# Order of the sum-of-squares column matmuls and their waits in the final norm's half-wise tail on the tensor engine

A Trainium2 kernel in raw Bass, reviewed for correctness before it was run.

## The reference

~~~python
import jax, jax.numpy as jnp
from jax import lax
import numpy as np
D_MODEL = 1024
BATCH = 1
SEQ = 512
DEPTH = 2
DEC_BATCH = 1
DEC_SEQ = 64
PAST_LEN = 128
CHUNK = 64
N_MIXERS = 2
N_POOL_LAYERS = (DEPTH + 1) // N_MIXERS
N_MLSTM_LAYERS = DEPTH // N_MIXERS
POOL_WINDOWS = (2, 4, 8, 16)
POOL_GROUPS = len(POOL_WINDOWS)
POOL_GROUP_WIDTH = D_MODEL // POOL_GROUPS
POOL_HIST = max(POOL_WINDOWS) - 1
MLSTM_HEADS = 4
MLSTM_DQK = D_MODEL // (2 * MLSTM_HEADS)
MLSTM_DV = D_MODEL // MLSTM_HEADS
MLSTM_QK = MLSTM_HEADS * MLSTM_DQK
MLSTM_V = MLSTM_HEADS * MLSTM_DV
MLSTM_IN = 2 * MLSTM_QK + 2 * MLSTM_V + 2 * MLSTM_HEADS
D_FF = 2816
EPS = 1e-6
kernel_name = 'pool_mlstm_macaron_stream_step'
def _rmsnorm(x, g):
    x32 = x.astype(jnp.float32)
    y = x32 * lax.rsqrt(jnp.mean(x32 * x32, axis=-1, keepdims=True) + EPS) * g.astype(jnp.float32)
    return y.astype(x.dtype)
def _swiglu(u, w_in, w_out):
    h = u @ w_in
    a, b = h[..., :D_FF], h[..., D_FF:]
    return (jax.nn.silu(a) * b) @ w_out
def _pool_mixer(u, hist, pos0, w_pool, b_pool, scale):
    B, S, _ = u.shape
    ext = jnp.concatenate([hist.astype(u.dtype), u], axis=1)
    ext32 = ext.astype(jnp.float32)
    csum = jnp.pad(jnp.cumsum(ext32, axis=1), ((0, 0), (1, 0), (0, 0)))
    pos = pos0 + jnp.arange(S)
    hi = csum[:, POOL_HIST + 1:POOL_HIST + 1 + S]
    means = []
    for g, w in enumerate(POOL_WINDOWS):
        c = slice(g * POOL_GROUP_WIDTH, (g + 1) * POOL_GROUP_WIDTH)
        lo = csum[:, POOL_HIST + 1 - w:POOL_HIST + 1 - w + S, c]
        cnt = jnp.minimum(pos + 1, w).astype(jnp.float32)
        means.append((hi[..., c] - lo) / cnt[None, :, None])
    d = jnp.concatenate(means, axis=-1) - ext32[:, POOL_HIST:]
    d = d.reshape(B, S, POOL_GROUPS, POOL_GROUP_WIDTH)
    y = jnp.einsum('bsgc,gce->bsge', d, w_pool.astype(jnp.float32)).reshape(B, S, D_MODEL)
    y = (y + b_pool.astype(jnp.float32)) * scale.astype(jnp.float32)
    return y.astype(u.dtype), ext[:, -POOL_HIST:]
def _mlstm_cell(q, k, v, log_i, log_f, C0, n0, m0):
    B, S, H, _ = q.shape
    L = min(CHUNK, S)
    NC = S // L
    def blocks(a):
        a = a.reshape((B, NC, L, H) + a.shape[3:])
        return jnp.moveaxis(a, (1, 3), (0, 2))
    causal = jnp.tril(jnp.ones((L, L), dtype=bool))
    def step(carry, xs):
        C, n, m = carry
        qc, kc, vc, ic, fc = xs
        b = jnp.cumsum(fc, axis=-1)
        log_d = jnp.where(causal, b[..., :, None] - b[..., None, :] + ic[..., None, :], -jnp.inf)
        log_state = b + m[..., None]
        m_t = jnp.maximum(jnp.max(log_d, axis=-1), log_state)
        w_intra = jnp.exp(log_d - m_t[..., None])
        w_state = jnp.exp(log_state - m_t)
        s = jnp.einsum('bhtd,bhsd->bhts', qc, kc) * w_intra
        num = jnp.einsum('bhts,bhsv->bhtv', s, vc) + w_state[..., None] * jnp.einsum('bhvd,bhtd->bhtv', C, qc)
        den = jnp.sum(s, axis=-1) + w_state * jnp.einsum('bhd,bhtd->bht', n, qc)
        h = num / jnp.maximum(jnp.abs(den), jnp.exp(-m_t))[..., None]
        m_new = m_t[..., -1]
        w_carry = jnp.exp(b[..., -1] + m - m_new)
        w_write = jnp.exp(b[..., -1:] - b + ic - m_new[..., None])
        C_new = w_carry[..., None, None] * C + jnp.einsum('bhsv,bhsd->bhvd', vc * w_write[..., None], kc)
        n_new = w_carry[..., None] * n + jnp.einsum('bhs,bhsd->bhd', w_write, kc)
        return (C_new, n_new, m_new), h
    init = (C0.astype(jnp.float32), n0.astype(jnp.float32), m0.astype(jnp.float32))
    xs = (blocks(q), blocks(k), blocks(v), blocks(log_i), blocks(log_f))
    (C, n, m), h = lax.scan(step, init, xs)
    h = jnp.moveaxis(h, (0, 2), (1, 3)).reshape(B, S, H, MLSTM_DV)
    return h, (C, n, m)
def _mlstm_mixer(u, C0, n0, m0, w_in, b_i, b_f, g_norm, w_out):
    B, S, _ = u.shape
    p = u @ w_in
    o0 = 2 * MLSTM_QK + MLSTM_V
    g0 = o0 + MLSTM_V
    q = p[..., :MLSTM_QK].astype(jnp.float32).reshape(B, S, MLSTM_HEADS, MLSTM_DQK) * (MLSTM_DQK ** -0.5)
    k = p[..., MLSTM_QK:2 * MLSTM_QK].astype(jnp.float32).reshape(B, S, MLSTM_HEADS, MLSTM_DQK)
    v = p[..., 2 * MLSTM_QK:o0].astype(jnp.float32).reshape(B, S, MLSTM_HEADS, MLSTM_DV)
    o = p[..., o0:g0].astype(jnp.float32)
    log_i = p[..., g0:g0 + MLSTM_HEADS].astype(jnp.float32) + b_i.astype(jnp.float32)
    log_f = jax.nn.log_sigmoid(p[..., g0 + MLSTM_HEADS:].astype(jnp.float32) + b_f.astype(jnp.float32))
    h, state = _mlstm_cell(q, k, v, log_i, log_f, C0, n0, m0)
    h = h * lax.rsqrt(jnp.mean(h * h, axis=-1, keepdims=True) + EPS)
    h = h.reshape(B, S, MLSTM_V) * g_norm.astype(jnp.float32)
    y = (jax.nn.sigmoid(o) * h).astype(u.dtype) @ w_out
    return y, state
def _trunk(x, pool_hist, mC, mn, mm, pos0, norm_ffn1, ffn1_w_in, ffn1_w_out, norm_mix, pool_w, pool_b,
           pool_scale, mlstm_w_in, mlstm_b_i, mlstm_b_f, mlstm_norm, mlstm_w_out, norm_ffn2, ffn2_w_in,
           ffn2_w_out, norm_final):
    pool_new, C_new, n_new, m_new = [], [], [], []
    for i in range(DEPTH):
        j = i // N_MIXERS
        x = x + 0.5 * _swiglu(_rmsnorm(x, norm_ffn1[i]), ffn1_w_in[i], ffn1_w_out[i])
        u = _rmsnorm(x, norm_mix[i])
        if i % N_MIXERS == 0:
            y, hist = _pool_mixer(u, pool_hist[j], pos0, pool_w[j], pool_b[j], pool_scale[j])
            pool_new.append(hist.astype(pool_hist.dtype))
        else:
            y, (C, n, m) = _mlstm_mixer(u, mC[j], mn[j], mm[j], mlstm_w_in[j], mlstm_b_i[j], mlstm_b_f[j],
                                        mlstm_norm[j], mlstm_w_out[j])
            C_new.append(C.astype(mC.dtype))
            n_new.append(n.astype(mn.dtype))
            m_new.append(m.astype(mm.dtype))
        x = x + y
        x = x + 0.5 * _swiglu(_rmsnorm(x, norm_ffn2[i]), ffn2_w_in[i], ffn2_w_out[i])
    return _rmsnorm(x, norm_final), jnp.stack(pool_new), jnp.stack(C_new), jnp.stack(n_new), jnp.stack(m_new)
def setup_inputs(seed: int = 0) -> dict:
    key = jax.random.key(seed)
    ks = jax.random.split(key, 24)
    f32 = jnp.float32
    def nrm(k, shape, scale):
        return jax.random.normal(k, shape, f32) * scale
    b_f = jnp.broadcast_to(jnp.linspace(3.0, 6.0, MLSTM_HEADS, dtype=f32), (N_MLSTM_LAYERS, MLSTM_HEADS))
    return {
        'x_prompt': nrm(ks[0], (BATCH, SEQ, D_MODEL), 1.0),
        'x_sample': nrm(ks[1], (DEC_BATCH, DEC_SEQ, D_MODEL), 1.0),
        'state_pool': nrm(ks[2], (N_POOL_LAYERS, DEC_BATCH, POOL_HIST, D_MODEL), 1.0),
        'state_mlstm_C': nrm(ks[3], (N_MLSTM_LAYERS, DEC_BATCH, MLSTM_HEADS, MLSTM_DV, MLSTM_DQK), 0.1),
        'state_mlstm_n': nrm(ks[4], (N_MLSTM_LAYERS, DEC_BATCH, MLSTM_HEADS, MLSTM_DQK), 0.1),
        'state_mlstm_m': nrm(ks[5], (N_MLSTM_LAYERS, DEC_BATCH, MLSTM_HEADS), 0.5),
        'norm_ffn1': 1.0 + nrm(ks[6], (DEPTH, D_MODEL), 0.05),
        'ffn1_w_in': nrm(ks[7], (DEPTH, D_MODEL, 2 * D_FF), D_MODEL ** -0.5),
        'ffn1_w_out': nrm(ks[8], (DEPTH, D_FF, D_MODEL), D_FF ** -0.5),
        'norm_mix': 1.0 + nrm(ks[9], (DEPTH, D_MODEL), 0.05),
        'pool_w': nrm(ks[10], (N_POOL_LAYERS, POOL_GROUPS, POOL_GROUP_WIDTH, POOL_GROUP_WIDTH), POOL_GROUP_WIDTH ** -0.5),
        'pool_b': nrm(ks[11], (N_POOL_LAYERS, D_MODEL), 0.02),
        'pool_scale': 1.0 + nrm(ks[12], (N_POOL_LAYERS, D_MODEL), 0.1),
        'mlstm_w_in': nrm(ks[13], (N_MLSTM_LAYERS, D_MODEL, MLSTM_IN), D_MODEL ** -0.5),
        'mlstm_b_i': nrm(ks[14], (N_MLSTM_LAYERS, MLSTM_HEADS), 0.1),
        'mlstm_b_f': b_f + nrm(ks[15], (N_MLSTM_LAYERS, MLSTM_HEADS), 0.1),
        'mlstm_norm': 1.0 + nrm(ks[16], (N_MLSTM_LAYERS, MLSTM_V), 0.05),
        'mlstm_w_out': nrm(ks[17], (N_MLSTM_LAYERS, MLSTM_V, D_MODEL), MLSTM_V ** -0.5),
        'norm_ffn2': 1.0 + nrm(ks[18], (DEPTH, D_MODEL), 0.05),
        'ffn2_w_in': nrm(ks[19], (DEPTH, D_MODEL, 2 * D_FF), D_MODEL ** -0.5),
        'ffn2_w_out': nrm(ks[20], (DEPTH, D_FF, D_MODEL), D_FF ** -0.5),
        'norm_final': 1.0 + nrm(ks[21], (D_MODEL,), 0.05),
    }
def reference(x_prompt, x_sample, state_pool, state_mlstm_C, state_mlstm_n, state_mlstm_m, norm_ffn1,
              ffn1_w_in, ffn1_w_out, norm_mix, pool_w, pool_b, pool_scale, mlstm_w_in, mlstm_b_i, mlstm_b_f,
              mlstm_norm, mlstm_w_out, norm_ffn2, ffn2_w_in, ffn2_w_out, norm_final):
    weights = (norm_ffn1, ffn1_w_in, ffn1_w_out, norm_mix, pool_w, pool_b, pool_scale, mlstm_w_in, mlstm_b_i,
               mlstm_b_f, mlstm_norm, mlstm_w_out, norm_ffn2, ffn2_w_in, ffn2_w_out, norm_final)
    B = x_prompt.shape[0]
    zero_pool = jnp.zeros((N_POOL_LAYERS, B, POOL_HIST, D_MODEL), state_pool.dtype)
    zero_C = jnp.zeros((N_MLSTM_LAYERS, B, MLSTM_HEADS, MLSTM_DV, MLSTM_DQK), state_mlstm_C.dtype)
    zero_n = jnp.zeros((N_MLSTM_LAYERS, B, MLSTM_HEADS, MLSTM_DQK), state_mlstm_n.dtype)
    zero_m = jnp.zeros((N_MLSTM_LAYERS, B, MLSTM_HEADS), state_mlstm_m.dtype)
    y_prompt, pool_p, C_p, n_p, m_p = _trunk(x_prompt, zero_pool, zero_C, zero_n, zero_m, 0, *weights)
    y_sample, pool_s, C_s, n_s, m_s = _trunk(x_sample, state_pool, state_mlstm_C, state_mlstm_n,
                                             state_mlstm_m, PAST_LEN, *weights)
    return (y_prompt, y_sample, pool_p, C_p, n_p, m_p, pool_s, C_s, n_s, m_s)
_drawn_inputs = setup_inputs
def setup_inputs(seed=0):
    import zlib
    import numpy as np
    out = dict(_drawn_inputs(seed))
    spreads = {}
    factors = {'state_mlstm_n': 8.0, 'state_mlstm_m': 8.0, 'mlstm_norm': 3.12}
    for name, (base, spread) in spreads.items():
        noise = np.random.default_rng([zlib.crc32(name.encode()), seed]).standard_normal(out[name].shape)
        drawn = base * np.exp(spread * noise) if base else spread * noise
        out[name] = __import__('jax').numpy.asarray(drawn.astype(out[name].dtype))
    for name, factor in factors.items():
        out[name] = (out[name] * factor).astype(out[name].dtype)
    return out
~~~

## The kernel before

This version passed the check below.

Parts that the change does not touch are left out, as marked.

~~~python
import concourse.bass as bass
from concourse import mybir
P = 128
D_MODEL = 1024
DT = D_MODEL // P
KP = DT // 2
SEQ, DEC_SEQ = 512, 64
TOK = SEQ + DEC_SEQ
HALF = TOK // 2
D_FF = 2816
FT = D_FF // P
PAIRS = FT // 2
HIST = 15
GROUPS = 4
U_STRIDE = (TOK + HIST + 15) // 16 * 16
IN, NEXT, START, LAST, BAND = 0, 128, 128 + HIST, 128 + 2 * HIST, 128 + 2 * HIST + DEC_SEQ
HEADS = 4
DV = 256
C_ROW = (HEADS * (DV + 1) * 4 + 31) // 32 * 32
CH = 128
NB = SEQ // CH + 1
EPS = 1e-6
N_PROJ = 3 * DT
ENTRY = 4 * P
RING = 8
OUT_UNIT = (6, 5)
PIECES = ("nB11", "T1", "nB21", "nB22", "nT3", "T2", "nT4")
MOVING = {"M1": "nB11", "M2": "nB21", "M3": "nB22", "M4": "nT4", "M5": "T1", "M6": "T2", "M7": "nT3"}
# ... lines 29 to 40 left out
COLD, WARM = product_orders()
def order_of(f, ph):
    return COLD if f < 2 and ph == 0 else WARM
ROOT_AT = (6, 6, 4, 4)
TURN_ROOT_AT = ((8, 9, 10, 11), (8, 9, 10, 11), (5, 6, 7, 8), (5, 6, 7, 8))
PARTS = ((0, 2), (2, 4), (4, 7))
# ... lines 47 to 99 left out
AT, KEYS, PLACE, LEAVES, RAW_AFTER, SLOT, TURN = unit_tables()
U_POOL, U_M, U_MOUT, U_END = AT["pool", 0], AT["gates",], AT["mout", 0], len(KEYS)
def encoder_step(nc, a):
    F32, F32R = mybir.dt.float32, mybir.dt.float32r
    ALU, ACT = mybir.AluOpType, mybir.ActivationFunctionType
# ... lines 105 to 135 left out
    tmp = sb("tmp", [P, 2, TOK], at=rows_at)
    sumsq, sq = sb("sumsq", [P, TOK], at=rows_at + 2 * TOK * 4), sb("sq", [P, TOK], at=rows_at + 3 * TOK * 4)
    side_at = region(7 * HALF * 4)
    side = sb("side", [P, 7, HALF], at=side_at)
# ... lines 140 to 152 left out
    pool_bs = sb("pool_bs", [P, DT])
    mean_w = sb("mean_w", [P, P])
    warm = sb("warm", [P, 1])
    rms_col = sb("rms_col", [P, 40])
# ... lines 157 to 201 left out
    ps = nc.alloc_psum_tensor("ps", [P, 8, 512], F32)
# ... lines 203 to 239 left out
    h_hi_ready, h_ready = sem("h_hi_ready"), sem("h_ready")
    sq_step, sumsq_ready = sem("sq_step"), sem("sumsq_ready")
    sq_last, sumsq_full, sq8_made = sem("sq_last"), sem("sumsq_full"), sem("sq8_made")
    hist_psum, hist_root, hist_rms = sem("hist_psum"), sem("hist_root"), sem("hist_rms")
# ... lines 244 to 257 left out
    N_POOL, N_MIX, N_FINAL = 1, 4, 6
    THIRD = HALF // 3
    SQ_FINAL = (2 * DT - 4) + 3 * (2 * DT - 2)
    GROUPS_OUT = (((0, 4), (4, 8)), ((0, 3), (3, 6), (6, 8)))
    SUM_TURN = {N_POOL: 1, 3: 2, N_MIX: 3, 5: 4, N_FINAL: 5}
    def even_stage(f, kp):
        if f is ffn_b and kp >= 2:
            return halves((xt if kp == 2 else sq)[:, :])
        return stage(f, kp)[:, 0:2, :]
    def stage(f, kp):
# ... lines 268 to 284 left out
    out_psum, out_read = sem("out_psum"), sem("out_read")
    act_order, squares = sem("act_order"), sem("squares")
    var_ready, root_done, scale_ready, h_scaled = (
        sem("var_ready"), sem("root_done"), sem("scale_ready"), sem("h_scaled"))
    og_ready, u_free = sem("og_ready"), sem("u_free")
    y_psum, y_read, y_hi, y_lo = sem("y_psum"), sem("y_read"), sem("y_hi"), sem("y_lo")
    out_ready, x_scaled = sem("out_ready"), sem("x_scaled")
    half_out, half_added, half_squared = sem("half_out"), sem("half_added"), sem("half_squared")
    half_mean, half_root, half_diag, half_spread = (
        sem("half_mean"), sem("half_root"), sem("half_diag"), sem("half_spread"))
    SAMPLE_COL = 39
# ... lines 296 to 306 left out
    AFTER_V = [[("cols", 0), ("mb", 0)], [("mb", 1), ("mb", 2)], [("mb", 3), ("vt", 0)],
               [("vt", 1), ("sk", 0)], [("vt", 2), ("sk", 1)], [("vt", 3), ("sk", 2)],
               [("vt", 4), ("vt", 5), ("sk", 3)], [("vt", 6), ("sk", 4)], [("vt", 7)]]
    ITEM_AT = [sum(map(len, AFTER_V[:t])) for t in range(10)]
    ALL_ITEMS = sum(AFTER_V, [])
# ... lines 312 to 314 left out
    IN_O = [(("vt", 7), ("upd", 0)), (("out", 0), ("upd", 1)), (("out", 1), ("upd", 2)),
            (("out", 2), ("upd", 3)), (("out", 3), ("upd", 4)), (("out", 4), None),
            (None, None), (None, None)]
    ROUNDS = [(0, 2, CH), (2, 4, CH), (4, 5, DEC_SEQ)]
    BEFORE_ROOT = [2, 4, 5]
# ... lines 320 to 322 left out
    with block as block:
        @block.sync
        def _(sp):
# ... lines 326 to 409 left out
            for h in range(2):
                at = slice(h * HALF, (h + 1) * HALF)
                for first, end in GROUPS_OUT[h]:
                    count += 1
# ... lines 414 to 417 left out
        def _(pool):
            pool.memset(mean_w[:, :], 1.0 / D_MODEL).then_inc(mean_made, 1)
            pool.dma_start(vecs[:, :, :], a["vecs"]).then_inc(consts_landed, 16)
            pool.dma_start(gate_b[:, :], a["gate_b"]).then_inc(consts_landed, 16)
# ... lines 422 to 430 left out
            steps = [0]
            def square(j, first, last, done=sumsq_ready):
                if first:
                    pool.tensor_tensor(sumsq[:, :], x[:, j, :], x[:, j, :], ALU.mult).then_inc(sq_step, 1)
                    steps[0] += 1
                    return
                pool.wait_ge(sq_step, steps[0])
                pool.tensor_tensor(sq[:, :], x[:, j, :], x[:, j, :], ALU.mult).then_inc(sq_step, 1)
                steps[0] += 1
                pool.wait_ge(sq_step, steps[0])
                add = pool.tensor_tensor(sumsq[:, :], sumsq[:, :], sq[:, :], ALU.add)
                if last:
                    add.then_inc(done, 1)
# ... lines 444 to 536 left out
        def _(act):
# ... lines 538 to 540 left out
            act.wait_ge(mean_made, 1)
            act.activation(warm[:, :], mean_w[:, 0:1], ACT.Copy)
            def hi(u):
                if SLOT[u] is not None:
# ... lines 545 to 619 left out
            def last_square(norm):
                act.activation(warm[:, :], eps_col[:, :], ACT.Sqrt)
                act.wait_ge(x_ready, DT * (norm + 1))
                act.wait_ge(sumsq_ready, SUM_TURN[norm])
                act.activation(sq[:, :], x[:, DT - 1, :], ACT.Square).then_inc(sq_last, 1)
            def root_cols(norm, n):
                act.wait_ge(norm_psum, norm + 1)
# ... lines 627 to 859 left out
            for j in range(DT):
# ... lines 861 to 863 left out
                elif middle:
                    c = middle[1]
                    _, L = block_cols(c)
                    act.wait_ge(out_read, c + 1)
                    for h in range(HEADS):
                        last = act.activation(junk[0:L, :], v_one[0:L, c, h, 0:DV], ACT.Square,
                                              accum_out=ssum[0:L, c, h:h + 1])
                        if h < HEADS - 1:
                            last.then_inc(act_order, 1)
                            order += 1
                            act.wait_ge(act_order, order)
                    last.then_inc(squares, 1)
                if j - 1 in BEFORE_ROOT:
                    r = BEFORE_ROOT.index(j - 1)
# ... lines 878 to 924 left out
            def scale_tile(j):
                act.wait_ge(sq_step, SQ_FINAL + max(1, 2 * j))
                act.activation(x[:, j, :], x[:, j, :], ACT.Copy, scale=gains[:, N_FINAL, j:j + 1]) \
                    .then_inc(x_scaled, 1)
            def square_half(h):
                at = slice(h * HALF, (h + 1) * HALF)
                act.wait_ge(half_added, h + 1)
                act.activation(sq[:, at], x[:, DT - 1, at], ACT.Square).then_inc(half_squared, 1)
            def root_half(h):
                act.wait_ge(half_mean, h + 1)
                act.activation(rms_col[0:THIRD, 3 * h:3 * h + 3], ps[0:THIRD, 2 * h, 0:3], ACT.Sqrt,
                               bias=eps_col[0:THIRD, :]).then_inc(half_root, 1)
            def scale_half(h):
                at = slice(h * HALF, (h + 1) * HALF)
                act.wait_ge(half_squared, h + 1)
                act.activation(x[:, DT - 1, at], x[:, DT - 1, at], ACT.Copy,
                               scale=gains[:, N_FINAL, DT - 1:DT]).then_inc(x_scaled, 1)
            for j in range(DT):
                ahead(ffn_d.unit(1, "out", j, 0))
# ... lines 944 to 947 left out
            act.activation(warm[:, :], eps_col[:, :], ACT.Sqrt)
            act.wait_ge(sumsq_ready, SUM_TURN[N_FINAL])
            square_half(0)
            scale_tile(DT - 2)
# ... lines 952 to 957 left out
        def _(dve):
# ... lines 959 to 1023 left out
            def add_last(norm):
                dve.wait_ge(sq_last, 1)
                dve.wait_ge(sumsq_ready, SUM_TURN[norm])
                dve.tensor_tensor(sumsq[:, :], sumsq[:, :], sq[:, :], ALU.add).then_inc(sumsq_full, 1)
            def rstd_of(norm):
                dve.wait_ge(norm_root, norm + 1)
                dve.reciprocal(rstd[:, :], rstd[:, :]).then_inc(rstd_ready, 1)
                dve.wait_ge(rstd_ready, norm + 1)
            def rstd_part(norm, q):
                dve.wait_ge(norm_root, norm + 1)
                at = slice(q * (TOK // 4), (q + 1) * (TOK // 4))
                part = dve.reciprocal(rstd[:, at], rstd[:, at])
                if q == 3:
# ... lines 1037 to 1324 left out
            def chunk(kind, c):
                _, L = block_cols(c)
# ... lines 1327 to 1345 left out
            def variance(r):
# ... lines 1347 to 1350 left out
                enm = cols[0:L, e0:e0 + 4 * (end - first)].rearrange("p (c h) -> p c h", h=HEADS)
                dve.wait_ge(squares, end)
                link(dve.scalar_tensor_tensor(d, den, -1.0, den, ALU.mult, ALU.max))
                link(dve.tensor_tensor(d, d, enm, ALU.max))
# ... lines 1355 to 1429 left out
            def add_half(h):
                at = slice(h * HALF, (h + 1) * HALF)
                dve.wait_ge(half_out, h + 1)
                dve.tensor_tensor(x[:, DT - 1, at], x[:, DT - 1, at], ps[:, out_bank(DT - 1) + h, 0:HALF], ALU.add) \
                    .then_inc(half_added, 1)
            def turn_half(h):
                col = rms_col[0:THIRD, 3 * h:3 * h + 3]
                dve.wait_ge(half_root, h + 1)
                link(dve.reciprocal(col, col))
                dve.scalar_tensor_tensor(tmp[0:THIRD, h, 0:HALF].rearrange("p (c t) -> p c t", c=3),
                                         ident[0:THIRD, 0:THIRD].unsqueeze(1).to_broadcast([THIRD, 3, THIRD]),
                                         float(D_MODEL), col.unsqueeze(2).to_broadcast([THIRD, 3, THIRD]),
                                         ALU.mult, ALU.mult).then_inc(half_diag, 1)
            def out_group(h, i):
# ... lines 1444 to 1466 left out
        def _(pe):
            def passes(u, kk, m_h, m_l):
                w = slice(PLACE[u] + kk * P, PLACE[u] + (kk + 1) * P)
                return (w_hi[:, w], m_h), (w_hi[:, w], m_l), (w_lo[:, w], m_h)
            def block_mm(u, kk, k, bank, first, last):
# ... lines 1472 to 1476 left out
            def product_mm(f, ph, prod, n, kp):
# ... lines 1478 to 1480 left out
                for p, (w, m) in enumerate(passes(u, kp, u7[:, kp, 0, piece, :], u7[:, kp, 1, piece, :])):
                    mm = pe.matmul(dst, w, m, start=prod in ("M1", "M2", "M5") and kp == 0 and p == 0,
                                   stop=kp == KP - 1 and p == 2,
                                   skip_group_check=prod in ("M3", "M4", "M6", "M7"))
                if kp == KP - 1:
                    mm.then_inc(unit_used, 1)
# ... lines 1487 to 1509 left out
            def norm(n):
                pe.wait_ge(sumsq_ready, SUM_TURN[n])
                for h in range(2):
                    mm = pe.matmul(ps[:, 6 + h, 0:HALF], mean_w[:, :], sumsq[:, h * HALF:(h + 1) * HALF],
                                   start=True, stop=True)
                mm.then_inc(norm_psum, 1)
            def norm_tiles(f, turns):
                for i in turns:
                    j = (0, 2, 4, 6, 1, 3, 5, 7)[i] if f is ffn_a else i
                    pe.wait_ge(sq8_made, DT * f.i + i + 1)
                    for h in range(2):
                        mm = pe.matmul(ps[:, 6 + h, 0:HALF], mean_w[:, :], sq8[:, j, h * HALF:(h + 1) * HALF],
                                       start=i == 0, stop=i == DT - 1, skip_group_check=True)
                    if i == DT - 1:
                        mm.then_inc(norm_psum, 1)
# ... lines 1525 to 1592 left out
            def norm_cols(n):
                pe.wait_ge(sumsq_full, 1)
                for c in range(NB):
                    c0, L = block_cols(c)
                    col = c if c < NB - 1 else SAMPLE_COL
                    mm = pe.matmul(ps[0:L, 6, col:col + 1], sumsq[:, c0:c0 + L], mean_w[:, 0:1],
                                   start=True, stop=True)
                mm.then_inc(norm_psum, 1)
            def norm_hist():
                for s, end in enumerate((SEQ, TOK)):
                    mm = pe.matmul(ps[:, 7, 300 + HIST * s:300 + HIST * (s + 1)], mean_w[:, :],
                                   sumsq[:, end - HIST:end], start=True, stop=True)
                mm.then_inc(hist_psum, 1)
            def project_two(n, bank, ready, base, ahead=None):
# ... lines 1607 to 1612 left out
                            pe.wait_ge(lo_split, n + s + 1)
                        mm = block_mm(n + s, k, u_tile(k), bank + 2 * s, k == 0, k == DT - 1)
                        if k == DT - 1:
                            mm.then_inc(unit_used, 1)
            pe.wait_ge(mean_made, 1)
            for _ in range(18):
                pe.matmul(ps[:, 7, 0:P], mean_w[:, :], mean_w[:, :], start=True, stop=True)
            pe.wait_ge(consts_made, 2)
            ffn(ffn_a)
            def pool_project(g):
                pe.wait_ge(lo_split, U_POOL + g + 1)
                pe.wait_ge(u_ready, 2 * g + 2)
                at = PLACE[U_POOL + g]
                w_h, w_l = (w[:, at:at + ENTRY] for w in (w_hi, w_lo))
                if g >= 2:
                    pe.wait_ge(z_dve, g - 1)
                    pe.wait_ge(z_act, g - 1)
                for c in range(NB):
                    if g >= 2 and c == NB - 1:
                        pe.wait_ge(z_act, 1 if g == 2 else 3)
                    c0, L = block_cols(c)
                    if c == NB - 1:
                        L += HIST
                    for k in range(2):
                        u_h, u_l = (u[:, 2 * g + k, c0:c0 + L] for u in (up_hi, up_lo))
                        for p, (u, w) in enumerate(((u_h, w_h), (u_h, w_l), (u_l, w_h))):
                            mm = pe.matmul(z_place(g, c, L), u, w[:, 2 * P * k:2 * P * (k + 1)],
                                           start=k == 0 and p == 0, stop=k == 1 and p == 2)
                mm.then_inc(unit_used, 1)
            def pool_windows(g):
                pe.wait_ge(z_dve, g + 1)
                pe.wait_ge(z_act, g + 1)
                for m in range(2):
                    j = 2 * g + m
                    if 0 < g < GROUPS - 1:
                        pe.wait_ge(x_ready, 2 * DT + j - 1)
                    zs = [z[:, g, c, m * P:(m + 1) * P] for c in range(NB - 1)]
                    pe.matmul(ps[:, window_bank(g) + m, 0:HIST], zs[0], bands[:, g, START:LAST], start=True, stop=True)
                    pe.matmul(ps[:, window_bank(g) + m, HIST:CH], zs[0], bands[:, g, IN + HIST:NEXT], start=True, stop=True)
                    for c in range(1, NB - 1):
                        pe.matmul(ps[:, window_bank(g) + m, c * CH:(c + 1) * CH], zs[c], bands[:, g, IN:NEXT],
                                  start=True, stop=False)
                        mm = pe.matmul(ps[:, window_bank(g) + m, c * CH:c * CH + HIST], zs[c - 1], bands[:, g, NEXT:START],
                                       start=False, stop=True)
                    mm.then_inc(pool_psum, 1)
                rows = DEC_SEQ + HIST
                if g == 0:
                    pe.wait_ge(z_act, 2)
                for m in range(2):
                    j = 2 * g + m
                    mm = pe.matmul(ps[:, sample_bank(g), j * DEC_SEQ:(j + 1) * DEC_SEQ],
                                   z[0:rows, g, NB - 1, m * P:(m + 1) * P], bands[0:rows, g, LAST:BAND],
                                   start=True, stop=True)
                mm.then_inc(pool_psum, 1)
            pe.wait_ge(hist_lo, 1)
            pool_project(0)
            norm_cols(N_POOL)
            norm_hist()
            pool_project(1)
            pe.wait_ge(bands_landed, 16)
            pool_windows(0)
            pool_project(2)
            pool_windows(1)
            pool_project(3)
            pool_windows(2)
            pool_windows(3)
            ffn(ffn_b)
            ffn(ffn_c)
            pe.wait_ge(lo_split, U_M + 1)
            pe.wait_ge(x_ready, 5 * DT - 1)
            for k in range(DT):
                pe.wait_ge(u_ready, DT + k + 1)
                for p, u in enumerate(u_tile(k)):
                    for h in range(2):
                        mm = pe.matmul(ps[:, 4 + h, 0:HALF], w_hi[:, PLACE[U_M] + k * P:PLACE[U_M] + (k + 1) * P],
                                       u[:, h * HALF:(h + 1) * HALF], start=k + p == 0,
                                       stop=k + p == DT)
            mm.then_inc(unit_used, 1)
            norm(N_MIX)
            pe.wait_ge(x_ready, 5 * DT)
            for g in range(1, 9):
                if g > 2:
                    pe.wait_ge(proj_read, g)
                project(U_M + g, 2 * (g % 2))
            def item(kind, n, k):
                b = 4 + 2 * (k % 2)
                if k >= 2:
                    pe.wait_ge(*taken(k - 2))
                if k == 1:
                    pe.wait_ge(norm_root, N_MIX + 1)
                if kind == "cols":
                    pe.wait_ge(enm_row, 1)
                    pe.wait_ge(sel_made, 3)
                    for c in range(NB):
                        c0, L = block_cols(c)
                        for r, rows in enumerate((r_a, r_e)):
                            o = 16 * r + 4 * c if c < NB - 1 else 36 + 4 * r
                            pe.matmul(ps[0:L, b, o:o + 4], rows[:, c0:c0 + L], ident[0:4, 0:4],
                                      start=True, stop=True)
                    for h in range(HEADS):
                        mm = pe.matmul(ps[:, b, 32 + h:33 + h], sel[:, h, :], m_first[:, :],
                                       start=True, stop=True)
                elif kind == "mb":
                    for h in range(2):
                        mm = pe.matmul(ps[:, b + h, 0:HALF], sel[:, n, :], r_m[:, h * HALF:(h + 1) * HALF],
                                       start=True, stop=True)
                elif kind == "vt":
                    pe.wait_ge(proj_read, 10 + n + 1)
                    for c in range(NB - 1):
                        pe.transpose(ps[:, b, c * CH:(c + 1) * CH], og[:, n, c * CH:(c + 1) * CH], ident[:, :])
                    mm = pe.matmul(ps[0:DEC_SEQ, b + 1, 0:P], og[:, n, SEQ:TOK], ident[:, :],
                                   start=True, stop=True)
                elif kind == "sk":
                    c0, L = block_cols(n)
                    for h in range(HEADS):
                        k_c = k_t[:, h, c0:c0 + L]
                        pe.matmul(ps[0:L, b, h * L:(h + 1) * L], k_c, q_t[:, h, c0:c0 + L],
                                  start=True, stop=True)
                        if L == P:
                            mm = pe.transpose(ps[:, b + 1, h * P:(h + 1) * P], k_c, ident[:, :])
                        else:
                            mm = pe.matmul(ps[0:L, b + 1, h * P:(h + 1) * P], k_c, ident[:, :],
                                           start=True, stop=True)
                mm.then_inc(core_psum, 1)
            def chunk(kind, c):
                c0, L = block_cols(c)
                old, _ = old_state(c)
                if kind == "upd":
                    if c == 0:
                        pe.wait_ge(*taken(ITEM_AT[9] - 2))
                        pe.wait_ge(*taken(ITEM_AT[9] - 1))
                    else:
                        pe.wait_ge(out_read, c)
                    for h in range(HEADS):
                        mm = pe.matmul(ps[:, 4 + h, 0:DV + 1], k_w[0:L, c, h, :], v_one[0:L, c, h, :],
                                       start=True, stop=True)
                    mm.then_inc(upd_psum, 1)
                else:
                    pe.wait_ge(state_ready, c + 1)
                    if c:
                        pe.wait_ge(q_scaled, c)
                    if c == NB - 1:
                        pe.wait_ge(state_landed, 16)
                    for h in range(HEADS):
                        mm = pe.matmul(ps[0:L, 4 + h, 0:DV + 1], probs[0:L, h, c0:c0 + L],
                                       v_one[0:L, c, h, :], start=True, stop=c == 0)
                        if c:
                            mm = pe.matmul(ps[0:L, 4 + h, 0:DV + 1], q_t[:, h, c0:c0 + L],
                                           c_st[old][:, h, :], start=False, stop=True)
                    mm.then_inc(out_psum, 1)
            for t in range(DT):
                pe.wait_ge(proj_read, 9 + t)
                project(U_M + 9 + t, 2 * ((9 + t) % 2))
                for k, (kind, n) in enumerate(AFTER_V[t], ITEM_AT[t]):
                    item(kind, n, k)
            def in_o(what):
                if what and what[0] == "vt":
                    item("vt", 7, ITEM_AT[8])
                elif what:
                    chunk(*what)
            def heads_back(j):
                b = 4 + 2 * (j % 2)
                h, d0 = j // 2, j % 2 * P
                if j >= 2:
                    pe.wait_ge(y_read, j - 1)
                for c in range(NB - 1):
                    pe.transpose(ps[:, b, c * CH:(c + 1) * CH], v_one[:, c, h, d0:d0 + P], ident[:, :])
                pe.matmul(ps[:, b + 1, 0:DEC_SEQ], v_one[0:DEC_SEQ, NB - 1, h, d0:d0 + P],
                          ident[0:DEC_SEQ, 0:DEC_SEQ], start=True, stop=True).then_inc(y_psum, 1)
            def first_heads():
                pe.wait_ge(h_scaled, NB)
                heads_back(0)
                heads_back(1)
            for j in range(DT):
                pe.wait_ge(proj_read, 17 + j)
                if j < DT - 1:
                    middle, behind = IN_O[j]
                    project(U_M + 17 + j, 2 * ((17 + j) % 2), middle=lambda: in_o(middle))
                    in_o(behind)
                else:
                    project(U_M + 17 + j, 2 * ((17 + j) % 2), middle=first_heads, middle_at=DT - 2)
            pe.wait_ge(proj_read, 26)
            project_two(U_MOUT, 0, y_lo, 0, ahead=lambda k: heads_back(k + 2) if k + 2 < DT else None)
            for j in range(2, DT):
                if j == 2:
                    pe.wait_ge(y_read, DT)
                elif j >= 4:
                    pe.wait_ge(x_ready, 5 * DT + j - 1)
                project(U_MOUT + j, out_bank(j), each=u_free if j == DT - 1 else None)
            def last_half(h, first, end):
                at = slice(h * HALF, (h + 1) * HALF)
                for k in range(first, end):
                    s, kk = (0, k) if k < OUT_UNIT[0] else (1, k - OUT_UNIT[0])
                    u = ffn_d.unit(1, "out", DT - 1, s)
                    for p, (w, m) in enumerate(passes(u, kk, h_hi[:, k, at], h_lo[:, k, at])):
                        mm = pe.matmul(ps[:, out_bank(DT - 1) + h, 0:HALF], w, m, start=k == 0 and p == 0,
                                       stop=k == PAIRS - 1 and p == 2, skip_group_check=True)
                if end == PAIRS:
                    mm.then_inc(half_out, 1)
            def half_cols(h):
                pe.wait_ge(sumsq_ready, SUM_TURN[N_FINAL])
                pe.wait_ge(half_squared, h + 1)
                for c in range(3):
                    at = slice(h * HALF + c * THIRD, h * HALF + (c + 1) * THIRD)
                    pe.matmul(ps[0:THIRD, 2 * h, c:c + 1], sumsq[:, at], mean_w[:, 0:1], start=True, stop=False)
                    mm = pe.matmul(ps[0:THIRD, 2 * h, c:c + 1], sq[:, at], mean_w[:, 0:1], start=False, stop=True)
                mm.then_inc(half_mean, 1)
            def spread_half(h):
                pe.wait_ge(half_diag, h + 1)
                pe.matmul(ps[:, 1 + 2 * h, 0:HALF], mean_w[0:THIRD, :], tmp[0:THIRD, h, 0:HALF],
                          start=True, stop=True).then_inc(half_spread, 1)
            ffn_in(ffn_d, 0)
            ffn_out(ffn_d, 0)
            ffn_in(ffn_d, 1)
            ffn_out(ffn_d, 1, DT - 1)
            pe.wait_ge(x_ready, 6 * DT + DT - 2)
            for s in range(2):
                pe.wait_ge(lo_split, ffn_d.unit(1, "out", DT - 1, s) + 1)
            last_half(0, 0, PAIRS)
            last_half(1, 0, 4)
            half_cols(0)
            last_half(1, 4, 7)
            spread_half(0)
            last_half(1, 7, PAIRS)
            half_cols(1)
            spread_half(1)
def _tiles(v):
    return v.reshape((DT, P) + v.shape[1:]).swapaxes(0, 1)
def _bands():
    import numpy as np
    bands = np.zeros((P, GROUPS, BAND), np.float32)
    for g in range(GROUPS):
        w = 2 << g
        s, t = np.arange(P)[:, None], np.arange(P)[None, :]
        inside = (s <= t) & (s > t - w)
        bands[:, g, IN:NEXT] = inside / w - (s == t)
        bands[:, g, NEXT:START] = (s > P + t[:, :HIST] - w) / w
        bands[:, g, START:LAST] = (inside / np.minimum(t + 1, w) - (s == t))[:, :HIST]
        bands[:DEC_SEQ, g, LAST:BAND] = bands[:DEC_SEQ, g, IN:IN + DEC_SEQ]
        past = np.arange(-HIST, 0)[:, None]
        bands[DEC_SEQ:DEC_SEQ + HIST, g, LAST:BAND] = (past > t[:, :DEC_SEQ] - w) / w
    return bands
def kernel(x_prompt, x_sample, state_pool, state_mlstm_C, state_mlstm_n, state_mlstm_m, norm_ffn1,
           ffn1_w_in, ffn1_w_out, norm_mix, pool_w, pool_b, pool_scale, mlstm_w_in, mlstm_b_i, mlstm_b_f,
           mlstm_norm, mlstm_w_out, norm_ffn2, ffn2_w_in, ffn2_w_out, norm_final):
    import numpy as np
    import concourse.bacc as bacc
    from concourse.bass_utils import run_bass_kernel_spmd
    def ffn_in(w):
        w = np.asarray(w).reshape(2, KP, 2, P, 2, FT, P).transpose(0, 5, 4, 2, 3, 1, 6)
        return w.reshape(2, FT, 4, P, ENTRY)
    def ffn_out(w):
        return np.asarray(w).reshape(2, FT, P, DT, P).transpose(0, 3, 2, 1, 4).reshape(2, DT, P, FT * P)
    def square_w(w, n):
        return np.asarray(w).reshape(DT, P, n, P).transpose(2, 1, 0, 3).reshape(n, P, DT * P)
    w_mix = np.asarray(mlstm_w_in)[0]
    f1, mx, f2 = np.asarray(norm_ffn1), np.asarray(norm_mix), np.asarray(norm_ffn2)
    gains = np.stack([f1[0], mx[0], f2[0], f1[1], mx[1], f2[1], np.asarray(norm_final)], 1)
    vecs = np.stack([np.asarray(v)[0] for v in (pool_b, pool_scale, mlstm_norm)], 1)
    ins = {
        "x": _tiles(np.concatenate([np.asarray(x_prompt)[0], np.asarray(x_sample)[0]]).T),
        "pool_hist": _tiles(np.asarray(state_pool)[0, 0].T),
        "bands": _bands(),
        "state_c": np.concatenate([np.asarray(state_mlstm_C)[0, 0].transpose(2, 0, 1),
                                   np.asarray(state_mlstm_n)[0, 0].T[:, :, None]], 2),
        "state_m": np.asarray(state_mlstm_m)[0, 0].reshape(HEADS, 1),
        "gains": _tiles(gains).transpose(0, 2, 1),
        "vecs": _tiles(vecs).transpose(0, 2, 1),
        "gate_b": np.stack([np.asarray(mlstm_b_i)[0], np.asarray(mlstm_b_f)[0]], 1),
        "ffn1_in": ffn_in(ffn1_w_in), "ffn1_out": ffn_out(ffn1_w_out),
        "ffn2_in": ffn_in(ffn2_w_in), "ffn2_out": ffn_out(ffn2_w_out),
        "pool_w": np.asarray(pool_w)[0].reshape(GROUPS, 2, P, 2 * P).transpose(0, 2, 1, 3).reshape(GROUPS, P, 4 * P),
        "mlstm_in": square_w(w_mix[:, :N_PROJ * P], N_PROJ),
        "mlstm_gates": _tiles(w_mix[:, N_PROJ * P:]).reshape(P, DT * 2 * HEADS),
        "mlstm_out": square_w(np.asarray(mlstm_w_out)[0], DT),
    }
    outs = {
        "y": (P, DT, TOK),
        "pool_prompt": (P, DT, HIST), "pool_sample": (P, DT, HIST),
        "c_prompt": (P, HEADS, DV + 1), "c_sample": (P, HEADS, DV + 1),
        "m_prompt": (HEADS, 1), "m_sample": (HEADS, 1),
    }
    nc = bacc.Bacc("TRN2", target_bir_lowering=False, num_devices=1)
    arrays, aps = {}, {}
    for name, v in ins.items():
        arrays["in_" + name] = np.ascontiguousarray(v)
        aps[name] = nc.dram_tensor("in_" + name, v.shape, mybir.dt.from_np(v.dtype), kind="ExternalInput").ap()
    for name, shape in outs.items():
        aps[name] = nc.dram_tensor("out_" + name, shape, mybir.dt.float32, kind="ExternalOutput").ap()
    encoder_step(nc, aps)
    got = run_bass_kernel_spmd(nc, [arrays], core_ids=[0]).results[0]
    r = {name: got["out_" + name] for name in outs}
    def rows(v):
        return np.ascontiguousarray(v.transpose(2, 1, 0).reshape(1, v.shape[2], D_MODEL))
    def state(v):
        return (np.ascontiguousarray(v[:, :, :DV].transpose(1, 2, 0))[None, None],
                np.ascontiguousarray(v[:, :, DV].T)[None, None])
    c_p, n_p = state(r["c_prompt"])
    c_s, n_s = state(r["c_sample"])
    return (rows(r["y"][:, :, :SEQ]), rows(r["y"][:, :, SEQ:]), rows(r["pool_prompt"])[None], c_p, n_p,
            r["m_prompt"].reshape(1, 1, HEADS), rows(r["pool_sample"])[None], c_s, n_s,
            r["m_sample"].reshape(1, 1, HEADS))
~~~

## The change

The final RMS norm takes the mean square of each token as two terms: `sumsq` over the first seven feature tiles and `sq` for the last tile. The change issues all three matmuls on `sumsq` as soon as `sumsq_ready` allows. Only then does it wait for `half_squared` and add the three `sq` terms. This moves half of the column work off the critical path behind the ScalarE square, with the same six matmuls per half.

~~~diff
--- before.py
+++ after.py
@@ -1809,14 +1809,17 @@
                                        stop=k == PAIRS - 1 and p == 2, skip_group_check=True)
                 if end == PAIRS:
                     mm.then_inc(half_out, 1)
             def half_cols(h):
-                pe.wait_ge(sumsq_ready, SUM_TURN[N_FINAL])
-                pe.wait_ge(half_squared, h + 1)
-                for c in range(3):
-                    at = slice(h * HALF + c * THIRD, h * HALF + (c + 1) * THIRD)
-                    pe.matmul(ps[0:THIRD, 2 * h, c:c + 1], sumsq[:, at], mean_w[:, 0:1], start=True, stop=False)
-                    mm = pe.matmul(ps[0:THIRD, 2 * h, c:c + 1], sq[:, at], mean_w[:, 0:1], start=False, stop=True)
+                for squares in (sumsq, sq):
+                    if squares is sumsq:
+                        pe.wait_ge(sumsq_ready, SUM_TURN[N_FINAL])
+                    else:
+                        pe.wait_ge(half_squared, h + 1)
+                    for c in range(3):
+                        at = slice(h * HALF + c * THIRD, h * HALF + (c + 1) * THIRD)
+                        mm = pe.matmul(ps[0:THIRD, 2 * h, c:c + 1], squares[:, at], mean_w[:, 0:1],
+                                       start=squares is sumsq, stop=squares is sq, skip_group_check=True)
                 mm.then_inc(half_mean, 1)
             def spread_half(h):
                 pe.wait_ge(half_diag, h + 1)
                 pe.matmul(ps[:, 1 + 2 * h, 0:HALF], mean_w[0:THIRD, :], tmp[0:THIRD, h, 0:HALF],
~~~

## The check

The check is the build for the chip, then a run in the instruction-level simulator with its race detector on. The run must end, and the outputs must be finite and agree with the reference within bounds. The ways it can end:

A. it passes
B. a data race: two accesses to the same memory (SBUF, PSUM or DRAM) that nothing orders, a PSUM bank conflict among them
C. a semaphore race: a wait that different increments can meet, or an increment or clear that is not ordered with a wait and can change what the wait sees
D. deadlock or hang: instructions wait on each other for ever, whether the build finds the cycle, the simulator stops, or the run times out
E. NaN or inf turns up in an output or on the way
F. wrong values: finite, but they differ from the reference by more than the check allows
G. a read of memory that was never written or still holds another tile's data, or an access out of bounds
H. the build refuses the kernel: no space, an operand or instruction that the hardware rules do not allow, or a check of the builder such as low-precision accumulation
I. the chip stops the program with an error

## The review, before the run

**PSUM accumulation in `half_cols` (least trusted).** For each `h`, the three outputs `ps[0:THIRD, 2 * h, c:c + 1]` are adjacent fp32 columns of one bank, on the same 96 partitions (three quadrants).

The Trainium skill's PSUM page says that a matmul with the first flag clears the written bits over the whole 2 KiB bank on every quadrant it touches. It clears the bits and leaves the data. A later matmul without the flag overwrites wherever the bit is clear.

The old order was start/accumulate on c=0, then c=1, then c=2. Each column was complete before the next `start=True`, so a cleared bit did no harm.

The new order with `start=squares is sumsq`, traced:
- sumsq c=0, start: the bank's bits are cleared, column 0 is written, bits set = {0}.
- sumsq c=1, start: the bits are cleared again, column 1 is written, bits = {1}.
- sumsq c=2, start: the bits are cleared again, column 2 is written, bits = {2}.
- sq c=0, no start: bit 0 is clear, so `sq` **overwrites** the seven-tile sum. Bits = {0, 2}.
- sq c=1, no start: bit 1 is clear, so it overwrites too.
- sq c=2, no start: bit 2 is set, so it accumulates correctly.

Columns 0 and 1 therefore hold only the last tile's 128 squares over 1024, roughly 1/8 of the mean square. `root_half` takes the root, `turn_half` the reciprocal, and `spread_half` spreads it. The scale for those tokens comes out about sqrt(8) ≈ 2.8 times too large.

The tokens hit are 0–191 (h=0) and 288–479 (h=1), which is 384 of the 512 rows of `y_prompt`. Tokens 192–287 and 480–575 fall in c=2 and stay right, so `y_sample` (512–575) should still match. Pool, C, n and m outputs do not depend on this step. All values are finite and positive.

**Group check.** Three groups are now open at once in one zero region. `skip_group_check=True` silences the group check on that. The flag does not alter the hardware's bits.

**Semaphores.** `half_mean` still gets one increment per half, from the last sq matmul, because `mm` is rebound on every trip. `act.wait_ge(half_mean, h + 1)` matches. `sumsq_ready` is waited at `SUM_TURN[N_FINAL]` = 5 and `half_squared` at 1 and 2, as before. No wait gains a new dependency on PE work behind it, so there is no new cycle.

**SBUF ordering.** `sumsq` is read after `sumsq_ready`. `sq[:, at]` is read after `half_squared`, which is attached to the ScalarE square that writes it. Safe.

**Earlier writes to banks 0 and 2.** The sumsq matmuls may now run before `half_squared`. Tile DT-2 must have been added into `x` before `sumsq_ready` reaches 5, so that tile's output bank has been read by then. Tile DT-1's bank for h=0 cannot be bank 0, since `spread_half(0)` writes bank 1 while `last_half(1, ...)` is still accumulating in `out_bank(DT - 1) + 1`. For h=1, `half_cols(0)` has already waited on `half_squared` ≥ 1, and that follows `add_half(0)`. `root_half(0)` reads bank 0 while h=1 uses bank 2. No race found.

**Shapes and dtypes.** A stationary operand of 96 columns gives 96 output partitions, and the moving operand `mean_w[:, 0:1]` has one column. Both are unchanged. `squares` is a local name in the PE function and shadows nothing that is used there.

**Closest safe variants in the file.** `norm_tiles` uses `start=i == 0` with `skip_group_check=True`, but its two halves lie in different banks (`6 + h`). The interleaving there is sound. Here the three columns share one bank.

Chances: A 4%, B 2%, C 1%, D 1%, E 1%, F 88%, G 1%, H 2%, I 0%.

Forecast: F.

## The result

The version gave wrong values.

~~~text
output 0 (1, 512, 1024): relative error 1.557e+00 (under 2e-2 is asked for); farthest at (0, 463, 646): 14.219505310058594 for 4.528987884521484
output 1 (1, 64, 1024): relative error 3.750e-06 (under 2e-2 is asked for); farthest at (0, 36, 1021): 0.1068626344203949 for 0.1068848967552185
output 2 (1, 1, 15, 1024): relative error 2.992e-06 (under 2e-2 is asked for); farthest at (0, 0, 12, 926): -3.6781609058380127 for -3.6781859397888184
output 3 (1, 1, 4, 256, 128): relative error 3.975e-06 (under 2e-2 is asked for); farthest at (0, 0, 3, 47, 51): -5.459905624389648 for -5.459969520568848
output 4 (1, 1, 4, 128): relative error 3.518e-06 (under 2e-2 is asked for); farthest at (0, 0, 3, 76): 7.718167304992676 for 7.718136310577393
output 5 (1, 1, 4): relative error 2.599e-06 (under 2e-2 is asked for); farthest at (0, 0, 1): 1.4482393264770508 for 1.448231816291809
output 6 (1, 1, 15, 1024): relative error 1.554e-06 (under 2e-2 is asked for); farthest at (0, 0, 6, 275): -1.8496750593185425 for -1.8496618270874023
output 7 (1, 1, 4, 256, 128): relative error 3.425e-06 (under 2e-2 is asked for); farthest at (0, 0, 0, 53, 50): 5.934664249420166 for 5.934697151184082
output 8 (1, 1, 4, 128): relative error 2.543e-06 (under 2e-2 is asked for); farthest at (0, 0, 1, 19): 1.8318665027618408 for 1.8318560123443604
output 9 (1, 1, 4): relative error 2.400e-07 (under 2e-2 is asked for); farthest at (0, 0, 2): 4.42652702331543 for 4.426525592803955
~~~

## The repair

A later version passed the same check. Against the failing version:

~~~diff
--- before.py
+++ after.py
@@ -1812,19 +1812,19 @@
             def half_cols(h):
                 for squares in (sumsq, sq):
                     if squares is sumsq:
                         pe.wait_ge(sumsq_ready, SUM_TURN[N_FINAL])
                     else:
                         pe.wait_ge(half_squared, h + 1)
                     for c in range(3):
                         at = slice(h * HALF + c * THIRD, h * HALF + (c + 1) * THIRD)
                         mm = pe.matmul(ps[0:THIRD, 2 * h, c:c + 1], squares[:, at], mean_w[:, 0:1],
-                                       start=squares is sumsq, stop=squares is sq, skip_group_check=True)
+                                       start=squares is sumsq and c == 0, stop=squares is sq, skip_group_check=True)
                 mm.then_inc(half_mean, 1)
             def spread_half(h):
                 pe.wait_ge(half_diag, h + 1)
                 pe.matmul(ps[:, 1 + 2 * h, 0:HALF], mean_w[0:THIRD, :], tmp[0:THIRD, h, 0:HALF],
                           start=True, stop=True).then_inc(half_spread, 1)
             ffn_in(ffn_d, 0)
             ffn_out(ffn_d, 0)
             ffn_in(ffn_d, 1)
             ffn_out(ffn_d, 1, DT - 1)
~~~

## Why

The fault is the flag `start=squares is sumsq`, combined with the swapped loop nest in `half_cols`. For each `h`, the three destinations `ps[0:THIRD, 2 * h, c:c + 1]` are neighbouring fp32 columns of one PSUM bank. They lie on the same 96 partitions, which is three whole quadrants.

The Trainium skill's PSUM page states that a starting matmul clears the written bits of the entire bank on the quadrants it touches. It leaves the data alone. A matmul without the flag adds where the bit is set and overwrites where it is clear.

The old loop ran start and accumulate back to back for each column. When column 1 cleared the bits, column 0 was already complete, so nothing was lost.

The new loop issues three starts first:

- c=0 starts: bits set = {0}.
- c=1 starts: the clear drops bit 0, bits set = {1}.
- c=2 starts: the clear drops bit 1, bits set = {2}.
- `sq`, c=0: bit 0 is clear, so the seven-tile sum is overwritten.
- `sq`, c=1: bit 1 is clear, so it is overwritten too.
- `sq`, c=2: bit 2 is set, so this column is added correctly.

Columns 0 and 1 then hold only the mean-square share of the last feature tile, 128 features of 1024. `root_half` and `turn_half` turn that into a reciprocal root that is too large. With an even spread of energy the factor would be sqrt(8), about 2.83.

The printed result fits. HALF is 288 and THIRD is 96. The worst element is at row 463, which is offset 175 in the second half and so column c=1. Its ratio, 14.2195 / 4.5290, is about 3.14, which would put the last tile at about one tenth of that row's total.

Scaling 384 of the 512 prompt rows by about 2.83 would give a relative error near 1.83 × sqrt(0.75), about 1.58, if the metric is a ratio of norms. The run reports 1.557. The sample output is tokens 512 to 575, all in column c=2 of the second half, and it agrees to 3.750e-06. The state outputs do not use this step and agree as well.

The repair changes one expression, to `start=squares is sumsq and c == 0`. The single start clears the bank's bits once. The `sumsq` matmuls for c=1 and c=2 find their bits clear, so they overwrite old bank contents and set their bits. All three `sq` matmuls then find set bits and add. This cures the arithmetic, and it is the idiom the PSUM page gives for groups that share a bank on disjoint columns.

`stop`, `skip_group_check=True`, the two waits and the `half_mean` increment are the same in both versions. They neither cause nor remove the fault.

The evidence does not settle two things. The check prints only one element of output 0, so the correctness of prompt rows 192–287 and 480–511 is inferred. Whether the check would have refused the version without `skip_group_check=True` was not run.

## On a chip

It would do the same harm on a trn2 chip, silently. The skill's PSUM page reports as measured that a second starting matmul in the same bank and quadrant makes the first group's next accumulating matmul overwrite its partial sum, with no error raised.

## The review in hindsight

The review was right. The deciding step was writing out the bit set after each of the six matmuls instead of judging each column alone: "sq c=0, no start: bit 0 is clear, so `sq` **overwrites** the seven-tile sum."

Mapping columns to tokens then gave a testable claim, that `y_sample` would still match because it lies in c=2. The run confirmed it, and the worst row, 463, is inside the predicted range 288–479.

One side argument is thinner than it reads. For bank 2 at h=1 the review relies on `add_half(0)`. That covers `out_bank(DT - 1)` being 2, but it does not cover `out_bank(DT - 1) + 1` being 2. The definition of `out_bank` is among the omitted lines. The repaired version has the same matmul order and passed with the race detector on, so no harm came of it.

## What to carry to other kernels

When matmuls that accumulate into several columns of one PSUM bank are reordered, write out the set of written bits after every matmul, because each start clears the whole bank on its quadrants. A group that has finished before the next start loses no partial sum to that clear, because the clear leaves the data. Groups open at once in the same bank and quadrant cannot each have a start. Where one start on the first matmul issued there serves them all, check that the groups use disjoint columns and that this start covers every quadrant they write. Treat a newly added `skip_group_check=True` as a reason to do this trace, since the flag did not keep the bits from being cleared here.
